# A change to a kernel

A Trainium2 kernel in raw Bass. Each change is traced through the code before it is run; then its result is given, and at the end why.

## The inputs

From the reference program:

~~~python
D_MODEL = 1024
BATCH = 1
SEQ = 512
DEPTH = 2
PLE_DIM = 256
D_FF = 2816
HEAD_DIM = 64
QBLK = 128
NUM_BUCKETS = 32
MAX_DISTANCE = 128
NEG = -1e30
FORCE = 1e6
EPS = 1e-6
NSA_HEADS = 6
NSA_KV_HEADS = 2
NSA_GROUP = NSA_HEADS // NSA_KV_HEADS
CMP_BLOCK = 32
CMP_STRIDE = 16
CMP_HIDDEN = 256
SLC_BLOCK = 64
N_SELECT = 16
WINDOW = 512
DIFF_HEADS = 4
DIFF_QK_DIM = HEAD_DIM // 2
HGRN_HEADS = 6
HGRN_KEY_DIM = 64
HGRN_VAL_DIM = 64
HGRN_CHUNK = 64
NSA_WIDTH = NSA_HEADS * HEAD_DIM
KV_WIDTH = NSA_KV_HEADS * HEAD_DIM
DIFF_WIDTH = DIFF_HEADS * HEAD_DIM
HGRN_WIDTH = HGRN_HEADS * HGRN_VAL_DIM
HGRN_KEY_WIDTH = HGRN_HEADS * HGRN_KEY_DIM
MIX_WIDTH = NSA_WIDTH + DIFF_WIDTH + HGRN_WIDTH
N_BIAS_HEADS = NSA_HEADS + DIFF_HEADS
IN_SIZES = (NSA_WIDTH, KV_WIDTH, KV_WIDTH, KV_WIDTH, KV_WIDTH, KV_WIDTH, KV_WIDTH, NSA_HEADS * 3,
            DIFF_WIDTH, DIFF_WIDTH, DIFF_WIDTH,
            HGRN_KEY_WIDTH, HGRN_KEY_WIDTH, HGRN_WIDTH, HGRN_WIDTH)
~~~

The reference program's inputs, by name, type and shape:

~~~text
x: float32 [1, 512, 1024]
p: float32 [2, 1, 512, 256]
rel_bias: float32 [32, 10]
hgrn_lb_logits: float32 [2, 384]
ffn1_norm: float32 [2, 1024]
ffn1_w_gate: float32 [2, 1024, 2816]
ffn1_w_up: float32 [2, 1024, 2816]
ffn1_w_down: float32 [2, 2816, 1024]
mix_norm: float32 [2, 1024]
w_in: float32 [2, 1024, 3474]
w_out: float32 [2, 1024, 1024]
nsa_q_norm: float32 [2, 64]
nsa_k_norm: float32 [2, 3, 64]
nsa_cmp_pos: float32 [2, 2, 32, 64]
nsa_cmp_w1: float32 [2, 2, 2048, 256]
nsa_cmp_w2: float32 [2, 2, 256, 64]
diff_q_norm: float32 [2, 32]
diff_k_norm: float32 [2, 32]
diff_lambda: float32 [2, 4, 32]
diff_subln: float32 [2, 64]
hgrn_out_norm: float32 [2, 64]
ffn2_norm: float32 [2, 1024]
ffn2_w_gate: float32 [2, 1024, 2816]
ffn2_w_up: float32 [2, 1024, 2816]
ffn2_w_down: float32 [2, 2816, 1024]
ple_norm: float32 [2, 1024]
ple_w_gate: float32 [2, 1024, 1024]
ple_w_proj: float32 [2, 256, 1024]
ple_post_norm: float32 [2, 1024]
~~~

## The kernel

This version passes the check below. Parts that the changes do not touch are left out, as marked.

~~~python
import math
from contextlib import ExitStack
import numpy as np
import concourse.bass as bass
from concourse import mybir
from concourse.alu_op_type import AluOpType as ALU
ACT = mybir.ActivationFunctionType
AX = mybir.AxisListType
F32 = mybir.dt.float32
F32R = mybir.dt.float32r
U32 = mybir.dt.uint32
P = 128
D_MODEL, SEQ, DEPTH, PLE_DIM, D_FF = 1024, 512, 2, 256, 2816
HEAD = 64
# ... lines 15 to 18 left out
CMP_BLOCK, CMP_STRIDE, CMP_HIDDEN = 32, 16, 256
NCMP = SEQ // CMP_STRIDE - 1
CPAD = 32
PAIRS = CMP_BLOCK // 2
DIFF_HEADS, DIFF_QK = 4, 32
HGRN_HEADS = 6
KT = D_MODEL // P
FT = D_FF // P
QT = SEQ // P
THIRDS = ((0, 8), (8, 15), (15, 22))
BIAS_HEADS = NSA_HEADS + DIFF_HEADS
LINE = P + SEQ
WIDE = KT * P
SLOTS = 3
AHEAD = 2
LEVELS = 9
# ... lines 35 to 46 left out
for _name, _n in (("ident", 128), ("ones", 128), ("sum64", 128), ("sum32", 128), ("half", 2), ("quarter", 4),
# ... lines 48 to 50 left out
NCONST = _at
_at = 0
SMALL = {}
for _name, _n in (("gq", 1), ("gdq", 1), ("gsub", 1), ("nlam", 1), ("lam2", 64), ("e", 8),
                  ("max", 3), ("tot", 3), ("rec", 3), ("lb", 6), ("lc", 6), ("li", 6), ("ab", 6), ("rt", 4),
                  ("nm", 16), ("sum", 16), ("coef", 16), ("t01", 3), ("cmax", 24), ("csum", 24), ("ccoef", 24)):
    SMALL[_name] = (_at, _n)
    _at += _n
NSMALL = _at
TILES = ["ck", "cv", "hf0", "hf1", "hf2", "hq0", "hq1", "hq2", "sk", "wk", "nq0", "nq1", "nq2", "dk0", "dk1", "dq0",
# ... lines 61 to 70 stand in the diff
CMP_PART_AT = {0: 2, 1: 3, 2: 3, 3: 4, 4: 5, 5: 6, 6: 7, 7: 8}
def chunk_order():
    order = []
# ... lines 74 to 82 stand in the diff
            order += [(name + "_gate", ft), (name + "_up", ft)]
        for dt in range(KT):
            order += [(name + "_down", dt, third) for third in range(3)]
    order += [("ple_proj", h) for h in range(2)]
    order += [("ple_gate", dt) for dt in range(KT)]
    return order
CHUNKS = chunk_order()
CHUNK = {key: n for n, key in enumerate(CHUNKS)}
NCHUNKS = len(CHUNKS)
EVERY = [(layer, key) for layer in range(DEPTH) for key in CHUNKS]
def chunk_width(key):
    if key[0].startswith("nat"):
        return 2 * NAT[key[0][3]]
# ... lines 96 to 104 left out
class Counts:
    def __init__(self, nc, ctx, known):
        self.nc, self.ctx, self.known, self.layer = nc, ctx, known, 0
        self.sems, self.n, self.seen, self.bank, self.frees, self.slot = {}, {}, {}, {}, {}, {}
        for kind in known.get("kinds", ()):
# ... lines 110 to 114 left out
    def tick(self, kind, *key, frees=None, layer=None):
        key = (self.layer if layer is None else layer, *key)
        self.n[kind] = self.n.get(kind, 0) + 1
        assert (kind, *key) not in self.seen, (kind, *key)
        self.seen[(kind, *key)] = self.n[kind]
        if frees is not None:
            content = (self.layer, frees)
            assert content not in self.frees, content
            self.frees[content] = (kind, *key)
        return self.sem(kind), 1
    def done(self, kind, *key, layer=None):
        if not self.known:
            return self.sem(kind), 1
        return self.sem(kind), self.known["seen"][(kind, self.layer if layer is None else layer, *key)]
# ... lines 129 to 133 left out
    def facts(self):
        return {"kinds": sorted(k for k in self.sems if k != "any"), "seen": self.seen, "frees": self.frees,
                "bank": self.bank, "slot": self.slot}
def layers(nc, a, known):
    nc.disable_value_cache = True
    ctx = ExitStack()
    with ctx:
# ... lines 141 to 150 left out
        xh, xl = sb("xh", [P, KT, SEQ], F32R), sb("xl", [P, KT, SEQ], F32R)
# ... lines 152 to 170 left out
        gates = sb("gates", [P, QT, 18])
# ... lines 172 to 177 left out
        vv = sb("vv", [P, QT, 4, P])
# ... lines 179 to 202 left out
        hv = sb("hv", [P, QT, 3, P])
# ... lines 204 to 231 left out
        def sm(name, k=0, n=1):
            at = SMALL[name][0] + k
            return small[:, at:at + n]
# ... lines 235 to 248 left out
        tick, done, freed = counts.tick, counts.done, counts.freed
        def bank_of(content):
            if not known:
                return main[0]
            which, n = known["bank"][(counts.layer, content)]
            return (main, side)[which][n % 4]
# ... lines 255 to 263 left out
        with nc.Block() as block:
# ... lines 265 to 326 left out
            def _(pe):
                turn, held = {0: 0, 1: 0}, {}
                def take(content, which=1, at=None):
                    if at is None:
                        at = turn[which] % 4
                        turn[which] += 1
                    if (which, at) in held:
                        layer, old = held[which, at]
                        pe.wait_ge(*freed(old, layer=layer))
                    held[which, at] = (counts.layer, content)
                    counts.bank[(counts.layer, content)] = (which, at)
                    return (main, side)[which][at]
                def three(out, lh, ll, rh, rl, start, stop, **kw):
                    nc.tensor.matmul(out, lh, rh, start=start, stop=False, **kw)
                    nc.tensor.matmul(out, lh, rl, start=False, stop=False, **kw)
                    return nc.tensor.matmul(out, ll, rh, start=False, stop=stop, **kw)
                def chunk(key):
                    c, n = counts.layer * NCHUNKS + CHUNK[key], chunk_width(key)
                    pe.wait_ge(*done("weights_lo", c, layer="all"))
                    return wh[:, c % SLOTS, 0:n], wl[:, c % SLOTS, 0:n]
                def from_x(key, stage=None, at=None):
                    out = take(key, 0, at)
                    h, l = chunk(key)
                    for k in range(KT):
                        if stage:
                            pe.wait_ge(*done("x_lo", stage, k))
                        ks = slice(k * P, (k + 1) * P)
                        mm = three(out[:], h[:, ks], l[:, ks], xh[:, k, :], xl[:, k, :], k == 0, k == KT - 1)
                    mm.then_inc(*tick("product", key))
# ... lines 356 to 361 left out
                def head_squares(name, blocks, n=SEQ):
                    out = take(("head_squares", name))
                    pe.wait_ge(*done("head_sq", name))
                    nc.tensor.matmul(out[:, 0:n], const_(blocks), zs[:, slot_of(name) % 2, 0:n], start=True,
                                     stop=True).then_inc(*tick("head_squares", name))
                def ffn(name):
# ... lines 368 to 372 left out
                    for dt in range(KT):
                        out = take((name + "_down", dt), 0)
                        for third, (lo, hi) in enumerate(THIRDS):
                            key = (name + "_down", dt, third)
                            h, l = chunk(key)
                            for f in range(lo, hi):
# ... lines 379 to 381 left out
                                mm = three(out[:], h[:, fs], l[:, fs], ffh[:, f, :], ffl[:, f, :], f == 0,
                                           f == FT - 1)
                            if third < 2:
                                mm.then_inc(*tick("product", key))
                        mm.then_inc(*tick("product", key))
                nat_outs = {}
                def project(group, step):
                    names = GROUP_OF[group]
                    if step < len(names):
# ... lines 391 to 394 left out
                        if name == TILES[1]:
                            out = take("turned")
                            pe.wait_ge(*done("factor", "mix"))
                            for t in range(QT):
                                ts = slice(t * P, (t + 1) * P)
                                mm = nc.tensor.transpose(out[:, ts], rb[:, ts], const_("ident"))
                            mm.then_inc(*tick("turned"))
                    elif group in NAT:
# ... lines 403 to 406 left out
                        for t in range(QT):
                            ts = slice(t * P, (t + 1) * P)
                            for kk in range(2):
                                k, ks = 2 * c + kk, slice(kk * w, (kk + 1) * w)
                                mm = three(nat_outs[group][t][:, 0:w], xh[:, k, ts], xl[:, k, ts], h[:, ks],
                                           l[:, ks], k == 0, k == KT - 1)
                        mm.then_inc(*tick("product", ("nat" + group, c)))
                    if 0 < step <= len(names) and names[step - 1] in NORMED:
                        name = names[step - 1]
                        head_squares(name, "sum32" if name[0] == "d" else "sum64")
                def level(p, lev):
                    g = p * LEVELS + lev
# ... lines 419 to 423 left out
                    outs = [take(("h", p, lev, hh)) for hh in range(2)]
                    if lev < 7:
                        parts = [(t * P, t * P, t * P, P) for t in range(QT)]
                    elif lev == 7:
                        parts = [(t * P, 2 * t * P, (2 * t + 1) * P, P) for t in range(2)]
                    else:
                        parts = [(2 * t * P, t * P, 2 * P, 2 * P) for t in range(2)]
                    for n, (o, s, t, w) in enumerate(parts):
                        for hh in range(2):
                            rows = slice(64 * hh, 64 * hh + 64)
                            first = hf[rows, p, :] if lev < 0 else zv[rows, g % 2, :]
                            second = hq[rows, p, :] if lev < 0 else zv[rows, g % 2, :]
                            mm = nc.tensor.matmul(outs[hh][:, o:o + w], first[:, s:s + P], second[:, t:t + w],
                                                  start=True, stop=True)
                            if n == len(parts) - 1:
                                mm.then_inc(*(tick("hgrn_scores", g, hh) if lev >= 0 else tick("hgrn_same", p, hh)))
                def hgrn_values(p):
                    out = take(("hgrn", p), 0)
                    pe.wait_ge(*freed(("h", p, 6, 1)))
                    pe.wait_ge(*freed(("h", p, 8, 1)))
                    for j in range(QT):
                        for hh in range(2):
                            rows = slice(HEAD * hh, HEAD * hh + HEAD)
                            mm = nc.tensor.matmul(out[rows, j * P:(j + 1) * P], hv[:, j, p, rows],
                                                  sdiag[:, hh, j * P:(j + 1) * P], start=(j == 0),
                                                  stop=False, skip_group_check=True)
                        for hh in range(2):
                            if j < QT - 1:
                                rows = slice(HEAD * hh, HEAD * hh + HEAD)
                                o = (0, 3, 5)[j] * P
                                mm = nc.tensor.matmul(out[rows, (j + 1) * P:SEQ], hv[:, j, p, rows],
# ... lines 455 to 473 stand in the diff
                    kv = k // 4
                    if k % 4 == 0:
                        hidden[kv] = take(("hidden", kv))
                        pe.wait_ge(*done("windows", kv))
                    pe.wait_ge(w1_in[k % W1_SLOTS], 16 * (counts.layer * W1_LOADS[k % W1_SLOTS] + k // W1_SLOTS + 1))
                    for m in range(4 * (k % 4), 4 * (k % 4) + 4):
                        mm = nc.tensor.matmul(hidden[kv][0:n2, 0:CMP_HIDDEN], w2c[:, m, :],
                                              w1[:, k % W1_SLOTS, m % 4, :],
                                              start=(m == 0), stop=(m == PAIRS - 1))
                    mm.then_inc(*tick("cmp_part", k))
                def cmp_turn(kv):
                    out = take(("hiddenT", kv))
                    pe.wait_ge(*done("cmp_gelu", kv))
                    for k in range(2):
                        mm = nc.tensor.transpose(out[:, k * n2:(k + 1) * n2], hid[0:n2, k * P:(k + 1) * P],
                                                 const_("ident")[0:n2, 0:n2])
                    mm.then_inc(*tick("cmp_turned", kv))
                def cmp_make(kv):
                    out = take(("compressed", kv))
                    pe.wait_ge(*freed(("hiddenT", kv)))
                    pe.wait_ge(*done("w2_padded", kv))
                    for g in range(2):
                        for k in range(2):
                            pad = w2p[:, kv, k, 1 - g:3 - g, :].rearrange("p a d -> p (a d)")
                            part = hidT[:, k, g * NCMP:(g + 1) * NCMP]
                            if kv == 0:
                                mm = nc.tensor.matmul(out[:, CPAD * g:CPAD * g + NCMP], pad, part,
                                                      start=(k == 0), stop=(k == 1))
                            else:
                                mm = nc.tensor.matmul(out[CPAD * g:CPAD * g + NCMP, 0:P], part, pad,
                                                      start=(k == 0), stop=(k == 1))
                    mm.then_inc(*tick("cmp_made", kv))
                def group_c():
                    for step in range(STEPS["C"]):
                        project("C", step)
# ... lines 509 to 521 left out
                def compressed_scores():
                    pe.wait_ge(*done("kc"))
                    pe.wait_ge(*done("normed", "nq2", 0))
                    for part, rs in enumerate(((0, 1), (2,))):
                        out = take(("cmp_scores", part))
                        for n, (r, i) in enumerate((r, i) for r in rs for i in range(QT)):
                            mm = nc.tensor.matmul(out[:, n * 2 * CPAD:(n + 1) * 2 * CPAD],
                                                  q[:, r, i * P:(i + 1) * P], kc[:], start=True, stop=True)
                        mm.then_inc(*tick("cmp_scores", part))
                def turn_compressed():
                    pe.wait_ge(*done("cmp_probs"))
                    for r in range(3):
                        out = take(("cmp_turn", r))
                        for i in range(QT):
                            mm = nc.tensor.transpose(out[0:2 * CPAD, i * P:(i + 1) * P], cp[:, r * QT + i, :],
                                                     const_("ident"))
                        mm.then_inc(*tick("cmp_probsT", r))
                def nsa():
                    outs = {}
                    for u in range(8):
# ... lines 542 to 556 left out
                        if u >= 2:
                            r, b = (u - 2) // 2, u % 2
                            for j in range(QT):
                                for g in range(NSA_KV):
                                    rows = slice(HEAD * g, HEAD * g + HEAD)
                                    pe.wait_ge(*freed(("t", u - 2, g, j)))
                                    mm = nc.tensor.matmul(outs[r][rows, j * P:SEQ], vv[:, j, b, rows],
                                                          probsT[g][:, col0(j):col0(j + 1)], start=False,
                                                          stop=False, skip_group_check=True)
                            mm.then_inc(*tick("values_used", u - 2))
# ... lines 567 to 570 left out
                        if 1 <= u <= 6:
                            for j in range(QT):
                                for g in range(NSA_KV):
                                    out = take(("t", u - 1, g, j))
                                    pe.wait_ge(*done("probs_scaled", u - 1, g, QT - 1))
                                    for i in range(j, QT):
                                        at = row0(i) + j * P
                                        mm = nc.tensor.transpose(out[:, i * P:(i + 1) * P],
                                                                 probs[(u - 1) % 2][g][:, at:at + P],
                                                                 const_("ident"))
                                    mm.then_inc(*tick("turned_probs", u - 1, g, j))
# ... lines 582 to 643 left out
                for layer in range(DEPTH):
# ... lines 645 to 652 left out
                    for h2 in range(2):
# ... lines 654 to 656 left out
                        for d in range(4):
                            out = take(("ple_out", 4 * h2 + d), 0)
                            for k in range(2):
                                ks = slice((2 * d + k) * P, (2 * d + k + 1) * P)
                                mm = three(out[:], h[:, ks], l[:, ks], embh[:, k, :], embl[:, k, :], k == 0, k == 1)
                            mm.then_inc(*(tick("product", key) if d == 3 else tick("product", key, d)))
# ... lines 663 to 666 left out
            def _(act):
                at = {"hi": 0, "logs": False}
                def log_tables():
                    if not at["logs"]:
                        nc.scalar.preload_act_table_set("natural_log_exp_and_others")
                        at["logs"] = True
                def split(upto):
                    upto = min(counts.layer * NCHUNKS + upto, len(EVERY) - 1)
                    while at["hi"] <= upto:
                        c = at["hi"]
                        n = chunk_width(EVERY[c][1])
                        act.wait_ge(raw_full[c % SLOTS], 16 * (c // SLOTS + 1))
                        if c >= SLOTS:
                            before, key = EVERY[c - SLOTS]
                            act.wait_ge(*done("product", key, layer=before))
                        nc.scalar.activation(wh[:, c % SLOTS, 0:n], raw[:, c % SLOTS, 0:n],
                                             ACT.Copy).then_inc(*tick("weights_hi", c, layer="all"))
                        at["hi"] += 1
                def split_x(stage, gain, k):
                    nc.scalar.activation(xh[:, k, :], x[:, k, :], ACT.Identity, bias=0.0,
                                         scale=col(gain, k)).then_inc(*tick("x_hi", stage, k))
# ... lines 688 to 695 left out
                def factor(name, out):
                    log_tables()
                    act.wait_ge(*done("squares", name))
                    nc.scalar.activation(out, bank_of(("squares", name))[:], ACT.Ln, bias=const_("eps"),
                                         scale=1.0 / D_MODEL).then_inc(
                                             *tick("factor_ln", name, frees=("squares", name)))
                    act.wait_ge(*done("factor_ln", name))
                    nc.scalar.activation(out, out, ACT.Exp, scale=-0.5).then_inc(*tick("factor", name))
                norm_order = []
                def head_square(name, operand, n=SEQ):
                    k = len(norm_order)
                    if k >= 2:
                        act.wait_ge(*done("head_squares", norm_order[k - 2]))
                    norm_order.append(name)
                    counts.slot[(counts.layer, name)] = k
                    nc.scalar.activation(zs[:, k % 2, 0:n], operand, ACT.Square).then_inc(*tick("head_sq", name))
                def head_factor(name, width, n=SEQ):
                    log_tables()
                    key = ("head_squares", name)
                    k = norm_order.index(name)
                    out = rn[k % 2][:, 0:n]
                    act.wait_ge(*done(*key))
                    if k >= 2:
                        act.wait_ge(*done(*NORM_READER[norm_order[k - 2]]))
                    nc.scalar.activation(out, bank_of(key)[:, 0:n], ACT.Ln, bias=const_("eps"),
                                         scale=1.0 / width).then_inc(*tick("head_ln", name, frees=key))
                    act.wait_ge(*done("head_ln", name))
                    nc.scalar.activation(out, out, ACT.Exp, scale=-0.5).then_inc(*tick("head_factor", name))
                def ffn(name, nxt, gain):
                    for ft in range(FT + 1):
                        at["logs"] = at["logs"] and ft == 0
                        if ft < FT:
# ... lines 728 to 734 left out
                            split(c + 1 + AHEAD)
                        if ft:
                            act.wait_ge(*done("h", name, ft - 1))
                            nc.scalar.activation(ffh[:, ft - 1, :], fu[:, (ft - 1) % 2, :],
                                                 ACT.Copy).then_inc(*tick("h_hi", name, ft - 1))
# ... lines 740 to 743 left out
                        if name == "ffn1" and ft == 1:
                            act.wait_ge(*done("exponents"))
                            nc.scalar.activation(sm("e", 0, 8), sm("e", 0, 8),
                                                 ACT.Exp).then_inc(*tick("exponentials"))
# ... lines 748 to 750 left out
                    for dt in range(KT):
                        for third in range(3):
                            split(CHUNK[(name + "_down", dt, third)] + AHEAD)
# ... lines 754 to 756 left out
                def project(group, step):
                    names = GROUP_OF[group]
                    if step < len(names):
                        name = names[step]
                        split(CHUNK[(name,)] + AHEAD)
                        if name == TILES[0]:
                            factor("mix", rb[:])
                        if name in NORMED:
                            act.wait_ge(*done("scaled", name))
                            head_square(name, z[:, Z_SLOT[name], :])
                    else:
                        split(CHUNK[("nat" + group, step - len(names))] + AHEAD)
# ... lines 769 to 796 stand in the diff
                        act.wait_ge(*done("log_forget", p - 1))
                    f = hf[:, p, :]
                    act.wait_ge(*done("scaled", f"hf{p}"))
                    nc.scalar.activation(ta[:], f, ACT.Abs).then_inc(*tick("forget", p, 0))
                    act.wait_ge(*done("forget", p, 0))
                    nc.scalar.activation(ta[:], ta[:], ACT.Exp, scale=-1.0).then_inc(*tick("forget", p, 1))
                    act.wait_ge(*done("forget", p, 1))
                    nc.scalar.activation(ta[:], ta[:], ACT.Ln,
                                         bias=const_("one")).then_inc(*tick("forget", p, 2))
                    act.wait_ge(*done("log_gap", p))
                    nc.scalar.activation(tb[:], tb[:], ACT.Abs).then_inc(*tick("forget", p, 3))
                    act.wait_ge(*done("forget", p, 3))
                    nc.scalar.activation(tb[:], tb[:], ACT.Exp, scale=-1.0).then_inc(*tick("forget", p, 4))
# ... lines 810 to 813 left out
                    nc.scalar.activation(f, f, ACT.Exp).then_inc(*tick("forget", p, 6))
                def decay(g):
                    p, lev = g // LEVELS, g % LEVELS
                    e = ev[:, g % 2, :]
                    if lev < 7:
                        act.wait_ge(*done("exponent", g, 1))
                        nc.scalar.activation(e, e, ACT.Exp).then_inc(*tick("decay", p, lev))
# ... lines 821 to 828 left out
                    for t in range(QT):
                        ts = slice(t * P, (t + 1) * P)
                        if t in before:
                            ins = nc.scalar.activation(e[:, ts], c[:, ts], ACT.Exp, bias=before[t],
                                                       scale=-1.0)
                        else:
                            ins = nc.scalar.activation(e[:, ts], c[:, ts], ACT.Exp, bias=behind[t])
                        ins.then_inc(*(tick("decay", p, lev) if t == QT - 1 else tick("decay", p, lev, t)))
                def far_scores(p, lev):
                    parts = ((0, 0, 1), (5, 1, 2)) if lev == 7 else ((1, 0, 2), (3, 2, 4))
                    for hh in range(2):
                        key = ("h", p, lev, hh)
                        act.wait_ge(*done("hgrn_scores", p * LEVELS + lev, hh))
                        if p:
                            act.wait_ge(*done("hgrn_values", p - 1))
                        else:
                            act.wait_ge(*done("log_forget", 2))
                        for n, (to, lo, hi) in enumerate(parts):
                            nc.scalar.activation(
                                soff[:, hh, to * P:(to + hi - lo) * P], bank_of(key)[:, lo * P:hi * P],
                                ACT.Copy).then_inc(*tick("far_scores", p, lev, hh, n,
                                                         frees=key if n else None))
# ... lines 851 to 873 stand in the diff
                    act.wait_ge(*done("decayed", 3 * LEVELS - 1, 1))
                    act.wait_ge(line_out, 16)
                    act.dma_start(biasA[:], bias_lines(0, NSA_HEADS)).then_inc(bias_in[0], 16)
                    hgrn_square(2)
                def load_w1(k):
                    act.dma_start(w1[:, k % W1_SLOTS], a["cmp_w1"][counts.layer, k // 4, k % 4]).then_inc(
                        w1_in[k % W1_SLOTS], 16)
                def load_compression():
                    act.wait_ge(*done("product", ("ffn1_down", KT - 1, 2)))
                    act.wait_ge(*done("h_lo", "ffn1", FT - 1))
# ... lines 884 to 886 left out
                def shift_pairs(kv):
                    act.wait_ge(*done("scaled", ("ck", "cv")[kv]))
# ... lines 889 to 892 left out
                def cmp_gelu(kv):
                    act.wait_ge(*done("cmp_part", 4 * kv + 3))
                    nc.scalar.activation(hid[0:2 * NCMP, :], bank_of(("hidden", kv))[0:2 * NCMP, 0:CMP_HIDDEN],
                                         ACT.Gelu_apprx_tanh).then_inc(
                                             *tick("cmp_gelu", kv, frees=("hidden", kv)))
                    at["logs"] = False
                def group_c():
                    load_compression()
                    for step in range(STEPS["C"]):
                        project("C", step)
# ... lines 903 to 917 left out
                        if step == 8:
                            act.wait_ge(*done("scaled", "hq2"))
# ... lines 920 to 927 left out
                def keep_compressed():
                    for r in range(3):
                        act.wait_ge(*done("cmp_probsT", r))
                        nc.scalar.activation(mixed[0:2 * CPAD, r, :], bank_of(("cmp_turn", r))[0:2 * CPAD, :],
                                             ACT.Copy).then_inc(*tick("cmp_kept", r, frees=("cmp_turn", r)))
                def turned(u):
                    for j in (0, 2):
                        for g in range(NSA_KV):
# ... lines 936 to 938 left out
                            nc.scalar.activation(probsT[g][:, col0(j):col0(j + 1)],
                                                 bank_of(("t", u, g, j))[:, j * P:SEQ],
                                                 ACT.Copy).then_inc(*tick("probsT_a", u, g, j,
                                                                          frees=("t", u, g, j)))
                def nsa():
                    act.dma_start(biasB[:], bias_lines(NSA_HEADS, DIFF_HEADS)).then_inc(bias_in[1], 16)
                    for u in range(8):
# ... lines 946 to 953 left out
                        if u >= 3 and u % 2 == 1:
                            r = (u - 3) // 2
                            act.wait_ge(*done("values_used", 2 * r + 1))
                            nc.scalar.activation(mixed[:, r, :], bank_of(("nsa", r))[:],
                                                 ACT.Copy).then_inc(*tick("mixed", r, frees=("nsa", r)))
# ... lines 959 to 964 left out
                def diff():
                    for n in range(DIFF_HEADS + 1):
# ... lines 967 to 975 left out
                        if n == 0:
                            act.wait_ge(*done("scaled", "hg2"))
# ... lines 978 to 1063 left out
            def _(dve):
                at = {"lo": 0}
                def split(upto):
                    upto = min(counts.layer * NCHUNKS + upto, len(EVERY) - 1)
                    while at["lo"] <= upto:
                        c = at["lo"]
                        n = chunk_width(EVERY[c][1])
                        dve.wait_ge(*done("weights_hi", c, layer="all"))
                        nc.vector.tensor_tensor(wl[:, c % SLOTS, 0:n], raw[:, c % SLOTS, 0:n],
                                                wh[:, c % SLOTS, 0:n], ALU.subtract).then_inc(
                                                    *tick("weights_lo", c, layer="all"))
                        at["lo"] += 1
# ... lines 1076 to 1181 left out
                def scaled(name, out):
                    dve.wait_ge(*done("product", (name,)))
                    nc.vector.tensor_tensor(out, bank_of((name,))[:], rb[:],
                                            ALU.mult).then_inc(*tick("scaled", name, frees=(name,)))
                def normed(name):
                    zz = z[:, Z_SLOT[name], :]
                    dve.wait_ge(*done("head_factor", name))
                    dve.wait_ge(*done("scaled", name))
                    t = int(name[-1]) if name[-1].isdigit() else 0
                    if name[:2] == "nq":
                        outs = [(q[:, t, :], sm("gq"))]
                    elif name[:2] == "dq":
                        outs = [(dq[:, t, :], sm("gdq"))]
                    elif name in ("sk", "wk"):
                        b = ("sk", "wk").index(name)
                        outs = [(kk[:, b, :], col("nk", 1 + b))]
                    else:
                        outs = [(dk[:, t, :], col("dk"))]
                    for n, (out, gain) in enumerate(outs):
                        key = ("normed", name, n - len(outs) + 1)
                        nc.vector.scalar_tensor_tensor(out=out, in0=zz, scalar=gain,
                                                       in1=rn[slot_of(name) % 2][:], op0=ALU.mult,
                                                       op1=ALU.mult).then_inc(*tick(*key))
                def project(group, step):
                    names = GROUP_OF[group]
                    if step < len(names):
                        name = names[step]
                        split(CHUNK[(name,)] + AHEAD)
                        if name == TILES[0]:
                            dve.wait_ge(*done("factor", "mix"))
                        if name[:2] in ("hf", "hq"):
                            scaled(name, {"hf": hf, "hq": hq}[name[:2]][:, int(name[2]), :])
                        elif name in ("ck", "cv"):
                            scaled(name, ckv[:, ("ck", "cv").index(name), :])
                        else:
                            scaled(name, z[:, Z_SLOT[name], :])
                        if name == TILES[1]:
                            dve.wait_ge(*done("turned"))
                            nc.vector.tensor_copy(sm("rt", 0, 4), bank_of("turned")[:, 0:SEQ:P]).then_inc(
                                *tick("factor_turned", frees="turned"))
                    elif group in NAT:
                        split(CHUNK[("nat" + group, step - len(names))] + AHEAD)
                    if 0 < step <= len(names) and names[step - 1] in NORMED:
                        normed(names[step - 1])
                def forget_gate(p, half):
# ... lines 1227 to 1244 left out
                    for t in range(QT):
                        ts = slice(t * P, (t + 1) * P)
# ... lines 1247 to 1266 left out
                def keep(p, lev):
                    V = nc.vector
                    for hh in range(2):
                        out = sdiag[:, hh, :].rearrange("p (t s) -> p t s", t=QT)
                        key = ("h", p, lev, hh)
                        src = bank_of(key)[:].rearrange("p (t s) -> p t s", t=QT)
                        if lev < 0:
                            dve.wait_ge(*done("hgrn_same", p, hh))
                            if p:
                                dve.wait_ge(*done("hgrn_values", p - 1))
                            eye = const_("ident")[:, None, :].broadcast_to([P, QT, P])
                            ins = V.tensor_tensor(out, src, eye, ALU.mult)
                        else:
                            dve.wait_ge(*done("hgrn_scores", p * LEVELS + lev, hh))
# ... lines 1281 to 1284 left out
                        ins.then_inc(*tick("near_scores", p, lev, hh, frees=key))
                def branch_gates():
                    V = nc.vector
                    dve.wait_ge(*done("gate_exp"))
                    link(V.tensor_scalar(gates[:], gates[:], 1.0, None, ALU.add))
                    link(V.reciprocal(gates[:], gates[:]))
                    link(V.tensor_scalar(gates[:, 0, 0:18:3], gates[:, 0, 0:18:3], const_("live"), None,
                                         ALU.mult))
                def hgrn():
                    for p in range(3):
                        for lev in range(-1, LEVELS):
                            g = p * LEVELS + lev
                            if lev >= 0:
# ... lines 1298 to 1309 stand in the diff
                                compressed_probs()
                def out_norm(key, tile, gain, kind, n):
                    dve.wait_ge(*done("head_factor", key))
                    nc.vector.scalar_tensor_tensor(out=mixed[:, tile, :], in0=bank_of(key)[:], scalar=gain,
                                                   in1=rn[slot_of(key) % 2][:], op0=ALU.mult, op1=ALU.mult).then_inc(
                                                       *tick(kind, n, frees=key))
                n2 = 2 * NCMP
                def cmp_windows(kv):
                    V = nc.vector
                    dve.wait_ge(shift_in[kv], 64 * (counts.layer + 1))
# ... lines 1320 to 1327 left out
                def cmp_hidden(kv):
# ... lines 1329 to 1331 left out
                    nc.vector.tensor_copy(hidT[:].rearrange("p k n -> p (k n)"),
                                          bank_of(("hiddenT", kv))[:, 0:2 * n2]).then_inc(
                                              *tick("hidT", kv, frees=("hiddenT", kv)))
                def group_c():
                    V = nc.vector
                    for step in range(STEPS["C"]):
                        project("C", step)
# ... lines 1339 to 1353 left out
                        if step == 6:
# ... lines 1355 to 1357 left out
                            V.tensor_copy(kv3, o[:, 0:2 * CPAD].rearrange("p (g n) -> p g n", g=2)[:, :, 0:NCMP]
                                          ).then_inc(*tick("kc_raw", frees=("compressed", 0)))
                        if step == 8:
                            dve.wait_ge(*done("kc_raw"))
                            dve.wait_ge(*done("head_factor", "kc"))
# ... lines 1363 to 1377 left out
                def compressed_scores():
                    V = nc.vector
                    mask = const_("cmask")
                    for part, (r0, nr) in enumerate(((0, 2), (2, 1))):
                        dve.wait_ge(*done("cmp_scores", part))
                        w = QT * 2 * CPAD
                        V.tensor_tensor(cp[:, r0 * QT:(r0 + nr) * QT, :].rearrange("p (r i) n -> p r (i n)", r=nr),
                                        bank_of(("cmp_scores", part))[:, 0:nr * w].rearrange(
                                            "p (r n) -> p r n", r=nr),
                                        mask[:, None, :].broadcast_to([P, nr, w]), ALU.add).then_inc(
                                            *tick("cmp_masked", part, frees=("cmp_scores", part)))
                    flat = cp[:].rearrange("p a (g n) -> p (a g) n", g=2)
                    dve.wait_ge(*done("cmp_masked", 1))
                    link(V.tensor_reduce(sm("cmax", 0, 24), flat, AX.X, ALU.max))
                    V.tensor_tensor(flat, flat, sm("cmax", 0, 24)[:, :, None].broadcast_to([P, 24, CPAD]),
                                    ALU.subtract).then_inc(*tick("cmp_minus_max"))
# ... lines 1394 to 1606 left out
    distance = SEQ - 1 - np.arange(LINE)
# ... lines 1608 to 1611 left out
    for lev in range(7):
# ... lines 1613 to 1632 left out
    parts = {**cut, "nq": nq}
# ... lines 1634 to 1639 left out
    for group, list_ in (("C", ("hi", "ng")), ("A", ("sv", "wv", "dv"))):
# ... lines 1641 to 1684 left out
~~~

## The check

Each version is built for the chip and then run in the instruction-level simulator with its race detector on. The run must end, and the outputs must be finite and agree with the reference within bounds. A version can fail by a data race, a semaphore race, a deadlock, NaN or inf, wrong values, a read of memory that it has not written, or a refusal by the build. The simulator fills memory that was never written with NaN and refuses most reads of bytes that still belong to an earlier tile.

## Change 1, to the kernel above

~~~diff
--- before.py
+++ after.py
@@ -61,10 +61,23 @@
          "dq1", "hg0", "hg1", "hg2"]
 NORMED = ["sk", "wk", "nq0", "nq1", "nq2", "dk0", "dk1", "dq0", "dq1"]
 Z_SLOT = {name: n % 3 for n, name in enumerate(TILES[8:])}
-GROUP_OF = {"C": TILES[0:8], "A": TILES[8:13], "B": TILES[13:20]}
+GROUP_OF = {"C": TILES[0:8], "A": ["nq0", "nq1", "nq2", "sk", "wk"], "B": TILES[13:20]}
 NAT = {"C": 402, "A": 512}
-STEPS = {"C": 12, "A": 9}
-BESIDE_HGRN = {(0, 1): 0, (0, 4): 1, (0, 8): 2, (1, 1): 3, (1, 5): 4, (2, 0): 5, (2, 2): 6, (2, 5): 7, (2, 8): 8}
+STEPS = {"C": 12}
+NAT_SLOTS = 8
+FIRST_SLOT, LAST_SLOT = 9, 26
+def slot_parts():
+    names, n = GROUP_OF["A"], LAST_SLOT - FIRST_SLOT + 1
+    units = [(name, k) for name in names for k in range(KT)]
+    parts, last = {}, {}
+    for s in range(n):
+        for name, k in units[len(units) * s // n:len(units) * (s + 1) // n]:
+            parts.setdefault(FIRST_SLOT + s, {}).setdefault(name, []).append(k)
+            last[name] = FIRST_SLOT + s
+    return parts, last
+PARTS, LAST_PART = slot_parts()
+def tiles_after(slot, distance):
+    return [name for name in GROUP_OF["A"] if LAST_PART[name] + distance == slot]
 BESIDE_NSA = {0: (0,), 1: (1, 2), 2: (3,), 3: (4,), 4: (5,), 5: (6,)}
 W1_SLOTS = 3
 W1_LOADS = [len(range(b, 8, W1_SLOTS)) for b in range(W1_SLOTS)]
@@ -74,9 +87,9 @@
     for name in ("ffn1", "mix", "ffn2"):
         if name == "mix":
             for group in "CAB":
-                order += [(tile,) for tile in GROUP_OF[group]]
-                if group in NAT:
-                    order += [("nat" + group, c) for c in range(4)]
+                nat = [("nat" + group, c) for c in range(4)] if group in NAT else []
+                own = [(tile,) for tile in GROUP_OF[group]]
+                order += nat + own if group == "A" else own + nat
             order += [("wout", dt) for dt in range(KT)]
             continue
         for ft in range(FT):
@@ -455,19 +468,48 @@
                                                       soff[:, hh, o:o + (QT - 1 - j) * P], start=False,
                                                       stop=False, skip_group_check=True)
                     mm.then_inc(*tick("hgrn_values", p))
+                def natural_half(c, half):
+                    w = NAT["A"]
+                    if c == 0 and half == 0:
+                        nat_outs["A"] = [take(("natA", t, "out"), 0) for t in range(QT)]
+                    h, l = chunk(("natA", c)) if half == 0 else nat_outs["chunk"]
+                    nat_outs["chunk"] = h, l
+                    k, ks = 2 * c + half, slice(half * w, (half + 1) * w)
+                    for t in range(QT):
+                        ts = slice(t * P, (t + 1) * P)
+                        mm = three(nat_outs["A"][t][:, 0:w], xh[:, k, ts], xl[:, k, ts], h[:, ks], l[:, ks],
+                                   k == 0, k == KT - 1)
+                    if half:
+                        mm.then_inc(*tick("product", ("natA", c)))
+                opened = {}
+                def tile_part(name, ks):
+                    if ks[0] == 0:
+                        opened[name] = (take((name,), 0), *chunk((name,)))
+                    out, h, l = opened[name]
+                    for k in ks:
+                        w = slice(k * P, (k + 1) * P)
+                        mm = three(out[:], h[:, w], l[:, w], xh[:, k, :], xl[:, k, :], k == 0, k == KT - 1)
+                    if ks[-1] == KT - 1:
+                        mm.then_inc(*tick("product", (name,)))
                 def hgrn():
-                    for p in range(3):
-                        for lev in range(-1, LEVELS):
-                            level(p, lev)
-                            if p and lev == 0:
-                                head_squares(("hgrn", p - 1), "sum64")
-                            if (p, lev) in BESIDE_HGRN:
-                                project("A", BESIDE_HGRN[p, lev])
-                            if (p, lev) == (2, 2):
-                                compressed_scores()
-                            if (p, lev) == (2, 7):
-                                turn_compressed()
-                        hgrn_values(p)
+                    for slot in range(3 * (LEVELS + 1)):
+                        p, lev = slot // (LEVELS + 1), slot % (LEVELS + 1) - 1
+                        level(p, lev)
+                        if p and lev < 0:
+                            hgrn_values(p - 1)
+                        if p and lev == 0:
+                            head_squares(("hgrn", p - 1), "sum64")
+                        if slot < NAT_SLOTS:
+                            natural_half(slot // 2, slot % 2)
+                        for name, ks in PARTS.get(slot, {}).items():
+                            tile_part(name, ks)
+                        for name in tiles_after(slot, 2):
+                            head_squares(name, "sum32" if name[0] == "d" else "sum64")
+                        if (p, lev) == (2, 2):
+                            compressed_scores()
+                        if (p, lev) == (2, 7):
+                            turn_compressed()
+                    hgrn_values(2)
                 n2 = 2 * NCMP
                 hidden = {}
                 def cmp_part(k):
@@ -769,28 +811,22 @@
                     if 0 < step <= len(names) and names[step - 1] in NORMED:
                         name = names[step - 1]
                         head_factor(name, DIFF_QK if name[0] == "d" else HEAD)
-                    if group in NAT and step == len(names) + 3:
+                    if step == len(names) + 3:
                         act.wait_ge(*done("product", ("nat" + group, 3)))
                         act.wait_ge(*done("factor_turned"))
                         for t in range(QT):
                             key = ("nat" + group, t, "out")
                             o = bank_of(key)
-                            if group == "C":
-                                nc.scalar.activation(hv[:, t, :, :], o[:, 0:3 * P].rearrange(
-                                    "p (a d) -> p a d", a=3), ACT.Copy, scale=sm("rt", t)).then_inc(
-                                        *tick("values", "C", t, 0))
-                                nc.scalar.activation(gates[:, t, :], o[:, 384:402], ACT.Copy,
-                                                     scale=sm("rt", t)).then_inc(
-                                                         *tick("values", "C", t, 3, frees=key))
-                            else:
-                                nc.scalar.activation(vv[:, t, :, :], o[:].rearrange("p (a d) -> p a d", a=4),
-                                                     ACT.Copy, scale=sm("rt", t)).then_inc(
-                                                         *tick("values", "A", t, frees=key))
-                        if group == "C":
-                            log_tables()
-                            act.wait_ge(*done("values", "C", QT - 1, 3))
-                            nc.scalar.activation(gates[:], gates[:], ACT.Exp,
-                                                 scale=-1.0).then_inc(*tick("gate_exp"))
+                            nc.scalar.activation(hv[:, t, :, :], o[:, 0:3 * P].rearrange(
+                                "p (a d) -> p a d", a=3), ACT.Copy, scale=sm("rt", t)).then_inc(
+                                    *tick("values", "C", t, 0))
+                            nc.scalar.activation(gates[:, t, :], o[:, 384:402], ACT.Copy,
+                                                 scale=sm("rt", t)).then_inc(
+                                                     *tick("values", "C", t, 3, frees=key))
+                        log_tables()
+                        act.wait_ge(*done("values", "C", QT - 1, 3))
+                        nc.scalar.activation(gates[:], gates[:], ACT.Exp,
+                                             scale=-1.0).then_inc(*tick("gate_exp"))
                 def forget_gate(p):
                     log_tables()
                     if p:
@@ -851,23 +887,41 @@
                 def hgrn_square(p):
                     act.wait_ge(*done("hgrn_values", p))
                     head_square(("hgrn", p), bank_of(("hgrn", p))[:])
+                def natural_values(ts):
+                    act.wait_ge(*done("product", ("natA", 3)))
+                    for t in ts:
+                        key = ("natA", t, "out")
+                        nc.scalar.activation(vv[:, t, :, :], bank_of(key)[:].rearrange("p (a d) -> p a d", a=4),
+                                             ACT.Copy, scale=sm("rt", t)).then_inc(
+                                                 *tick("values", "A", t, frees=key))
                 def hgrn():
                     log_tables()
                     for p in range(3):
                         for lev in range(-1, LEVELS):
                             g = p * LEVELS + lev
+                            slot = g + p + 1
                             if lev >= 0 and g + 2 < 3 * LEVELS:
                                 decay(g + 2)
                             if p and lev == -1:
                                 hgrn_square(p - 1)
-                            if p and lev == 0:
+                            if p and lev == 1:
                                 head_factor(("hgrn", p - 1), HEAD)
+                            for name in tiles_after(slot, 3):
+                                head_factor(name, DIFF_QK if name[0] == "d" else HEAD)
                             if lev >= 7:
                                 far_scores(p, lev)
+                            if slot < NAT_SLOTS and slot % 2 == 0:
+                                split(CHUNK[("natA", slot // 2)] + AHEAD)
+                            if slot in (NAT_SLOTS, NAT_SLOTS + 1):
+                                natural_values(((0, 1), (2, 3))[slot - NAT_SLOTS])
+                            for name, ks in PARTS.get(slot, {}).items():
+                                if ks[0] == 0:
+                                    split(CHUNK[(name,)] + AHEAD)
+                            for name in tiles_after(slot, 1):
+                                act.wait_ge(*done("scaled", name))
+                                head_square(name, z[:, Z_SLOT[name], :])
                             if (p, lev) == (2, 7):
                                 keep_compressed()
-                            if (p, lev) in BESIDE_HGRN:
-                                project("A", BESIDE_HGRN[p, lev])
                             if (p, lev) == (2, 4):
                                 act.wait_ge(*done("cmp_minus_max"))
                                 nc.scalar.activation(cp[:], cp[:], ACT.Exp).then_inc(*tick("cmp_exp"))
@@ -1298,12 +1352,20 @@
                                 exponents(g + 2)
                             if lev < 7:
                                 keep(p, lev)
-                            if p and lev == 0:
+                            if p and lev == 1:
                                 out_norm(("hgrn", p - 1), 4 + p, col("hout"), "hgrn_out", p - 1)
                             if (p, lev) == (0, 0):
                                 branch_gates()
-                            if (p, lev) in BESIDE_HGRN:
-                                project("A", BESIDE_HGRN[p, lev])
+                            slot = g + p + 1
+                            for name in tiles_after(slot, 1):
+                                scaled(name, z[:, Z_SLOT[name], :])
+                            if slot < NAT_SLOTS and slot % 2 == 0:
+                                split(CHUNK[("natA", slot // 2)] + AHEAD)
+                            for name, ks in PARTS.get(slot, {}).items():
+                                if ks[0] == 0:
+                                    split(CHUNK[(name,)] + AHEAD)
+                            for name in tiles_after(slot, 3):
+                                normed(name)
                             if (p, lev) == (2, 3):
                                 compressed_scores()
                             if (p, lev) == (2, 5):
~~~

### Trace

**Step 1. The hunks in order.**
- Constants: group A becomes nq0, nq1, nq2, sk, wk; `STEPS["A"]` and `BESIDE_HGRN` go; `PARTS`, `LAST_PART` and `tiles_after` arrive.
- `chunk_order`: natA's four chunks move ahead of A's tiles (ring `wh`, `wl`, `raw`).
- PE: `natural_half` and `tile_part` (main banks) are new. `hgrn` runs by slot, and `hgrn_values(p - 1)` moves behind `level(p, -1)`.
- ACT `project`: the natA branch leaves; the C branch stays.
- ACT `hgrn`: `natural_values` writes `vv`, the hgrn factor moves to lev 1, and squares, factors and splits go by slot (`zs`, `rn`).
- DVE `hgrn`: `out_norm` moves to lev 1; `scaled`, `split` and `normed` go by slot (`z`, `q`, `kk`).

**Step 2. Slot arithmetic.** There are 40 units over 18 slots, with bounds `40*s//18`. s=0 gives units 0 and 1; s=3 gives 6 and 7; s=7 gives 15 and 16; s=14 gives 31 and 32; s=17 gives 37 to 39. Last slots are nq0 12, nq1 16, nq2 19, sk 23, wk 26. Opening slots are 9, 13, 16, 20, 23. Distances 1, 2, 3 give scaled and square at 13, 17, 20, 24, 27, sums at 14, 18, 21, 25, 28, and factor and normed at 15, 19, 22, 26, 29. The last slot is 29, so nothing falls off the end. ACT and DVE use `g + p + 1 = 10p + lev + 1`, which matches PE's `slot // 10`, `slot % 10 - 1`.

**Step 3. Weight ring.** Can PE want a chunk that nobody split? C's last split is natC3+2, covering natA0 and natA1. Slot 0 splits natA2, slot 2 natA3, slot 4 nq0, slot 6 nq1. Slot 9 then splits nq2, slot 13 sk, slot 16 wk, slot 20 dk0, slot 23 dk1. Every chunk is split before it opens. Reuse waits on chunk c-3's product: slot 16's split of wk needs product nq1, ticked in PE slot 16 before nq2's `chunk`, whose weights already exist. Slot 23 is alike: `tile_part("sk", [7])` comes first by dict order and ticks; wk was split at 16. DVE's split follows `weights_hi` in the same order. The ring is live and guarded.

**Step 4. Main banks.** Number natA's banks 0 to 3. Slot 0 needs all four natC banks freed, which ACT does at step 11 of group C, ahead of `hgrn`. Product natA3 ticks in PE slot 7; ACT frees t0 and t1 in slot 8, t2 and t3 in slot 9. nq0 takes bank 0 (slot 9), hgrn0 bank 1 (slot 10), nq1 bank 2 (13), nq2 bank 3 (16). In slot 20, hgrn1 takes bank 0, freed by `scaled(nq0)` at DVE 13, and sk takes bank 1, freed by `out_norm` at DVE 12. wk takes bank 2 in slot 23 (`scaled(nq1)`, DVE 17), and hgrn2 takes bank 3 (`scaled(nq2)`, DVE 20). Each take carries `pe.wait_ge(*freed(...))`.
Could an open tile group lose its sum to another group's start? The Trainium skill's PSUM page says that first_mm clears bits only in its own bank and written quadrants. Concurrent groups sit in different banks, so the partial sums survive.

**Step 5. Delayed `hgrn_values`.** Does `keep(1, -1)` overwrite `sdiag` early? It waits `done("hgrn_values", p - 1)`, and so does `far_scores` for `soff`. Is there a cycle in slot 10? PE runs `level(1, -1)`, reusing lev 7's side banks freed by ACT 8, then waits on `freed(("h", 0, 6, 1))` (DVE 7) and `freed(("h", 0, 8, 1))` (ACT 9). Neither needs slot 10 of another engine. ACT 10's square and DVE 10's keep then proceed. Slot 20 repeats this with ACT 19.

**Step 6. Side banks where they are tightest.** Slot 21 takes L, L, hgrn1 sum, nq2 sum: four. Slot 22's two reuse the L pair (DVE 21). Slot 23's two reuse both sums, freed by `head_ln` in ACT 22, which precedes ACT 23's wait on product sk. `compressed_scores` reuses slot 22's pair (DVE 22). Slot 25 reuses the compressed scores' banks, freed in DVE 24; slot 27 reuses the sk sum, freed in ACT 26.
Slot 28 takes L, L, the wk sum, then three turns. Turns 1 and 2 reuse lev 7's banks, freed by `far_scores(2, 7)`, which ACT issues before `keep_compressed`. Slot 29's first bank is the wk sum, freed by `head_factor(wk)` in ACT 29, before `far_scores(2, 8)`; its second is turn 0, freed in ACT 28. No cycle shows.

**Step 7. `zs` and `rn`.** Do factors keep the order of squares? The squares go hgrn0 (10), nq0 (13), nq1 (17), hgrn1 then nq2 (20), sk (24), wk (27), hgrn2. PE sums go 11, 14, 18, 21, 21, 25, 28, with hgrn1 first in 21. Factors go 12, 15, 19, 22, 22, 26, 29, with hgrn1 first again. The `rn` wait on k-2: nq1 waits hgrn0's reader (DVE 12), hgrn1 waits nq0's (15), nq2 waits nq1's (19), sk waits hgrn1's (22), wk waits nq2's (22). `NORM_READER` itself is left out, but its names are unchanged. Shifting the hgrn factor to lev 1 agrees on ACT and DVE.

**Step 8. `z` slots.** `Z_SLOT` still counts in the old order: nq0 2, nq1 0, nq2 1, sk 0, wk 1. Does sk overwrite nq1? `scaled(sk)` is DVE 24; `normed(nq1)` was DVE 19 and waited for a factor behind ACT's square of the same slot, and `normed(nq2)` in DVE 22 waits for a factor that itself waited for `normed(nq1)`. wk (27) follows `normed(nq2)` (22), which PE waits for in slot 23, ahead of the product wk that `scaled(wk)` waits for. dk0, dk1 and dq0 find slots 2, 0, 1 finished.

**Step 9. Consumers.** `compressed_scores` in PE 23 waits `done("normed", "nq2", 0)`, DVE 22; `q` is complete, since nq0 and nq1 precede it. `kk` is now written after `q`. Would nsa rely on nq2 alone? PE's nsa score lines are left out. sk is written in DVE 26, and slot 29's levels pass behind DVE 27 through the cmp_turn and lev 6 frees. wk's write in DVE 29 precedes DVE's nsa work, but whether an explicit wait covers it cannot be read, so this remains the residual risk.
`vv` keeps its tick. The removed `factor_turned` wait is still made earlier on ACT, in group C. Copy from PSUM with an SBUF scale is legal for ScalarE, as before. Group B's steps end at 6, so the unguarded `step == len(names) + 3` cannot fire there.

**Step 10. Weighing.** Ring, banks, norm rotation and `z` all close on printed waits. The riskiest new access is bank reuse around slots 28 and 29, closed by `head_factor(name, ...)` standing before `far_scores(p, lev)`. The left-out nsa lines that read `kk` and the host packing leave some doubt. The forecast is that the version passes.

Verdict before the run: it passes the check (chance of passing: 84 in 100).

### Result

The version passed the check. It also gave the right result on a Trainium2 chip.

## Why change 1 passed

A near version deadlocked:

~~~text
DeadlockException: Deadlock detected!
simulate(): machine quiescent with 5 timeline(s) still parked — deadlock:
  Core 0: ACT waits for PE, PE waits for ACT.
  Core 0: ACT is stuck at I-13471 (EventSemaphore, just before kernel.py:883): hgrn_scores (Sem184) is 52 and must be >= 53. PE I-3874 (Matmult, kernel.py:449) would add 1, but comes 3 instructions after I-3871, where PE is stuck; 55 more instructions would add to it.
  Core 0: PE is stuck at I-3871 (EventSemaphore, just before kernel.py:449): head_ln (Sem178) is 7 and must be >= 8. ACT I-13480 (Activation, kernel.py:762) would add 1, but comes 7 instructions after I-13471, where ACT is stuck; 22 more instructions would add to it.
[cut]
~~~

From that version to this one:

~~~diff
--- before.py
+++ after.py
@@ -907,4 +907,6 @@
                             if p and lev == 1:
                                 head_factor(("hgrn", p - 1), HEAD)
+                            for name in tiles_after(slot, 3):
+                                head_factor(name, DIFF_QK if name[0] == "d" else HEAD)
                             if lev >= 7:
                                 far_scores(p, lev)
@@ -916,6 +918,4 @@
                                 if ks[0] == 0:
                                     split(CHUNK[(name,)] + AHEAD)
-                            for name in tiles_after(slot, 3):
-                                head_factor(name, DIFF_QK if name[0] == "d" else HEAD)
                             for name in tiles_after(slot, 1):
                                 act.wait_ge(*done("scaled", name))
~~~

The tightest place is PE slot 29. Slot 28 (`p` 2, `lev` 7) makes six side-bank takes: two level banks, the wk sum, and three turns. With four side banks, the first `take` of `level(2, 8)` gets the wk sum's bank. It waits for the `head_ln` tick that `head_factor("wk")` makes with `frees=key`.

The near version issued `head_factor(name, ...)` after `far_scores(p, lev)` in the same ACT slot. ACT stopped with `hgrn_scores` at 52, needing 53. With two ticks per `g`, 53 is `g` 26, `hh` 0: `far_scores(2, 8)`. PE stopped with `head_ln` at 7, needing 8. That is likely wk, after kc, hgrn0, nq0, nq1, hgrn1, nq2 and sk (kc's own tick is left out). PE's I-3874 would have given the score, ACT's I-13480 the free: a cycle on every schedule.

In this version the `tiles_after(slot, 3)` loop stands before `if lev >= 7`. The wk factor needs only the wk sum from PE slot 28 and the reader of nq2's `rn` slot, DVE slot 22, so it can finish first. The next level bank is turn 0's, freed in ACT slot 28. The rule, from code and message: an in-order engine must issue the free of a bank before waiting for the product that takes that bank.

The trace in hindsight. The forecast was right. Step 6 decided it: it counted slot 28's takes, found the wk sum under slot 29's first bank, and closed it with `head_factor(wk)` before `far_scores(2, 8)`, exactly the order the near version lacked. Steps 7 and 9 rested partly on left-out lines, `NORM_READER` and the nsa score lines that read `kk`. The result settles both doubts for this version, host packing included, and the chip run gave the right result.

To carry over. When work sharing a rotating set of PSUM banks is moved between slots, find the tightest slot, name whose bank each take reuses, and check that the freeing engine issues that free before any wait on what the take will produce.
